# A change to a kernel

A Trainium2 kernel in Tile. Each change is traced through the code before it is run; then its result is given, and at the end why.

## The inputs

From the reference program:

~~~python
D_MODEL = 1024
BATCH = 1
SEQ = 512
DEPTH = 2
GRID_W = 64
HEAD_DIM = 64
A_HEADS = 8
A_KV_HEADS = 2
B_HEADS = 8
B_KV_HEADS = 2
C_HEADS = D_MODEL // HEAD_DIM
Q_BLOCK = 128
WINDOW = 128
NA_KH = 8
NA_KW = 16
MEM_TOKENS = 256
MEM_HEADS = 4
MEM_HEAD_DIM = D_MODEL // MEM_HEADS
D_FF = 256 * ((8 * D_MODEL // 3 + 255) // 256)
ROPE_THETA = 10000.0
LN_EPS = 1e-5
RMS_EPS = 1e-6
ALPHA = (2.0 * DEPTH) ** 0.25
BETA = (8.0 * DEPTH) ** -0.25
N_EVEN = (DEPTH + 1) // 2
N_ODD = DEPTH // 2
A_Q = A_HEADS * HEAD_DIM
A_KV = A_KV_HEADS * HEAD_DIM
B_Q = B_HEADS * HEAD_DIM
B_KV = B_KV_HEADS * HEAD_DIM
AB_IN = A_Q + 2 * A_KV + B_Q + 2 * B_KV
AB_OUT = (A_HEADS + B_HEADS) * HEAD_DIM
AB_SPLITS = [A_Q, A_Q + A_KV, A_Q + 2 * A_KV, A_Q + 2 * A_KV + B_Q, A_Q + 2 * A_KV + B_Q + B_KV]
C_WIDTH = C_HEADS * HEAD_DIM
kernel_name = "hybrid_axial_window_neighbourhood_encoder"
_drawn_inputs = setup_inputs
def setup_inputs(seed: int = 0) -> dict:
    key = jax.random.key(seed)
    ks = jax.random.split(key, 20)
    nrm = jax.random.normal
    f32 = jnp.float32
    d_sc = D_MODEL ** -0.5
    return {
        "x": nrm(ks[0], (BATCH, SEQ, D_MODEL), f32),
        "mem": nrm(ks[1], (BATCH, MEM_TOKENS, D_MODEL), f32),
        "ln_g": 1.0 + 0.02 * nrm(ks[2], (DEPTH, 4, D_MODEL), f32),
        "ln_b": 0.02 * nrm(ks[3], (DEPTH, 4, D_MODEL), f32),
        "ffn_w_gate": nrm(ks[4], (DEPTH, 2, D_MODEL, D_FF), f32) * d_sc,
        "ffn_w_up": nrm(ks[5], (DEPTH, 2, D_MODEL, D_FF), f32) * d_sc,
        "ffn_w_down": nrm(ks[6], (DEPTH, 2, D_FF, D_MODEL), f32) * (D_FF ** -0.5) * BETA,
        "ab_w_in": nrm(ks[7], (N_EVEN, D_MODEL, AB_IN), f32) * d_sc,
        "ab_w_out": nrm(ks[8], (N_EVEN, AB_OUT, D_MODEL), f32) * (AB_OUT ** -0.5) * BETA,
        "ab_q_gain": 1.0 + 0.02 * nrm(ks[9], (N_EVEN, HEAD_DIM), f32),
        "ab_k_gain": 1.0 + 0.02 * nrm(ks[10], (N_EVEN, HEAD_DIM), f32),
        "ab_sink": 0.5 * nrm(ks[11], (N_EVEN, B_HEADS), f32),
        "c_w_in": nrm(ks[12], (N_ODD, D_MODEL, 3 * C_WIDTH), f32) * d_sc,
        "c_w_out": nrm(ks[13], (N_ODD, C_WIDTH, D_MODEL), f32) * (C_WIDTH ** -0.5) * BETA,
        "c_rpb": 0.1 * nrm(ks[14], (N_ODD, C_HEADS, 2 * NA_KH - 1, 2 * NA_KW - 1), f32),
        "mem_w_q": nrm(ks[15], (DEPTH, D_MODEL, D_MODEL), f32) * d_sc,
        "mem_w_kv": nrm(ks[16], (DEPTH, D_MODEL, 2 * D_MODEL), f32) * d_sc,
        "mem_w_o": nrm(ks[17], (DEPTH, D_MODEL, D_MODEL), f32) * d_sc * BETA,
    }
def setup_inputs(seed=0):
    import zlib
    import numpy as np
    out = dict(_drawn_inputs(seed))
    spreads = {}
    factors = {'ab_q_gain': 8.0, 'ab_k_gain': 8.0, 'ab_sink': 8.0, 'c_rpb': 8.0}
    for name, (base, spread) in spreads.items():
        noise = np.random.default_rng([zlib.crc32(name.encode()), seed]).standard_normal(out[name].shape)
        drawn = base * np.exp(spread * noise) if base else spread * noise
        out[name] = __import__('jax').numpy.asarray(drawn.astype(out[name].dtype))
    for name, factor in factors.items():
        out[name] = (out[name] * factor).astype(out[name].dtype)
    return out
~~~

## The kernel

This version passes the check below. Parts that the changes do not touch are left out, as marked.

~~~python
# ... lines 1 to 3 stand in the diff
import concourse.bass as bass
import concourse.tile as tile
from concourse import mybir
from concourse._compat import with_exitstack
from concourse.masks import make_identity
F32 = mybir.dt.float32
F32R = mybir.dt.float32r
I32 = mybir.dt.int32
AF = mybir.ActivationFunctionType
ALU = mybir.AluOpType
AX = mybir.AxisListType
P = 128
D = 1024
S = 512
NT = S // P
KB = D // P
DFF = 2816
MEM = 256
GRID_W = 64
ROWS = S // GRID_W
ALPHA = 4.0 ** 0.25
LN_EPS = 1e-5
RMS_EPS = 1e-6
BIG = 1e30
C_BLOCKS = [(0, 12, 0), (12, 12, 0), (24, 16, 16), (40, 12, 32), (52, 12, 32)]
# ... lines 29 to 37 stand in the diff
        self.t2p = pool("t2p", 32)
        self.vpp = pool("vpp", 4)
        self.raw = pool("raw", 2)
        self.wp = pool("wp", 7)
        self.sm = pool("sm", 8)
        self.psp = pool("psp", 8, space=bass.MemoryType.PSUM)
        self.dram = pool("dram", 1, space=bass.MemoryType.DRAM)
        self.n = 0
# ... lines 46 to 57 stand in the diff
            nc.scalar.copy(hi, src)
            nc.vector.tensor_tensor(out=lo, in0=src, in1=hi.bitcast(F32), op=ALU.subtract)
        else:
            nc.scalar.activation(hi, src, AF.Copy, scale=scale)
            nc.vector.scalar_tensor_tensor(
                out=lo, in0=src, scalar=scale, in1=hi.bitcast(F32), op0=ALU.mult, op1=ALU.subtract
            )
    def mm3(self, ps, st, mv, first, last, **kw):
        mm = self.nc.tensor.matmul
        mm(ps, st[0], mv[0], start=first, stop=False, **kw)
        mm(ps, st[0], mv[1], start=False, stop=False, **kw)
# ... lines 69 to 83 stand in the diff
    def w_cols(self, w, c0):
        src = w[:, c0 : c0 + 256].rearrange("(k p) f -> p k f", p=P)
        return self.weights(
            [(0, P, src)], (KB, 256), [lambda r, i=i: r[:, :, i * P : (i + 1) * P] for i in range(2)]
        )
    def w_cols_k(self, w, c0):
        src = w[:, c0 : c0 + 256].rearrange("(k p) f -> p k f", p=P)
        return self.weights(
            [(0, P, src)], (KB, 256), [lambda r, i=i: r[:, 4 * i : 4 * i + 4, :] for i in range(2)]
        )
    def w_cols512(self, w, c0):
        got = []
        for q in range(2):
            src = w[q * 512 : (q + 1) * 512, c0 : c0 + 512].rearrange("(k p) f -> p k f", p=P)
            got += self.weights(
                [(0, P, src)], (4, 512), [lambda r, i=i: r[:, 2 * i : 2 * i + 2, :] for i in range(2)]
            )
        return got
    def w_rows(self, w, r0):
        src = w[r0 : r0 + 256, :].rearrange("(b p) f -> p b f", p=P)
        return self.weights([(0, P, src)], (2, D), [lambda r, i=i: r[:, i, :] for i in range(2)])
    def w_rows_pairs(self, w, r0):
        srcs = [
            (64 * s, 64 * s + 64, w[r0 + 256 * s : r0 + 256 * s + P, :].rearrange("(b p) f -> p b f", p=64))
            for s in range(2)
        ]
        return self.weights(srcs, (2, D), [lambda r, i=i: r[:, i, :] for i in range(2)])
    def rsqrt(self, half, n, tag):
        nc = self.nc
        y = self.small(n, tag + "y")
        t = self.small(n, tag + "t")
        magic = float(0x5F3759DF - (1 << 22) - (1 << 31))
        nc.vector.tensor_scalar(y.bitcast(I32), half.bitcast(I32), -0.5, magic, ALU.mult, ALU.add)
        for _ in range(3):
            if n == 1:
                nc.vector.scalar_tensor_tensor(out=t, in0=y, scalar=y, in1=half, op0=ALU.mult, op1=ALU.mult)
            else:
                nc.vector.tensor_tensor(out=t, in0=y, in1=y, op=ALU.mult)
                nc.vector.tensor_tensor(out=t, in0=t, in1=half, op=ALU.mult)
            nc.vector.scalar_tensor_tensor(out=y, in0=t, scalar=1.5, in1=y, op0=ALU.subtract, op1=ALU.mult)
        return y
# ... lines 125 to 131 stand in the diff
            if natural:
                src = ps.rearrange("p (k c r) -> p k r c", k=4, r=ROWS)
                for k in range(4):
                    hi, lo = (
                        z[:, 4 * q + k, :].rearrange("p (r c) -> p r c", r=ROWS)[:, :, 16 * t : 16 * t + 16]
                        for z in (self.xh, self.xl)
                    )
                    self.split(src[:, k], hi, lo)
            else:
                src = ps.rearrange("p (k n) -> p k n", k=4)
                hi, lo = (z[:, 4 * q : 4 * q + 4, t * P : (t + 1) * P] for z in (self.xh, self.xl))
                self.split(src, hi, lo)
    def xT(self, k, lo, hi):
        return self.xh[:, k, lo:hi], self.xl[:, k, lo:hi]
    def load_ln(self, i):
        nc = self.nc
        g, b = [], []
        for name, to in (("ln_g", g), ("ln_b", b)):
            for h in range(2):
                z = self.t2(F32)
                nc.gpsimd.dma_start(out=z, in_=self.a[name][i : i + 1, h * 512 : (h + 1) * 512].broadcast_to([P, 512]))
                to.append(z)
        return g, b
    def layer_norm(self, t, st, gb):
        nc = self.nc
        g, b = gb
        x = self.x[t]
        mv = self.small(2, "mv")
        nc.vector.bn_aggr(out=mv, in_=st)
        half = self.small(1, "lnh")
        nc.vector.tensor_scalar(half, mv[:, 1:2], LN_EPS / ALPHA**2, 0.5, ALU.add, ALU.mult)
        r = self.rsqrt(half, 1, "ln")
        for h in range(2):
            v = x[:, h * 512 : (h + 1) * 512]
            nc.vector.scalar_tensor_tensor(out=v, in0=v, scalar=mv[:, 0:1], in1=g[h], op0=ALU.subtract, op1=ALU.mult)
            nc.vector.scalar_tensor_tensor(out=v, in0=v, scalar=r, in1=b[h], op0=ALU.mult, op1=ALU.add)
    def down(self, acts, wts, coef, ln=None):
        nc = self.nc
        n = len(acts)
# ... lines 171 to 177 stand in the diff
                    self.mm3(ps, a, w, i == 0, i == n - 1)
                v = self.x[t][:, h * 512 : (h + 1) * 512]
                nc.vector.scalar_tensor_tensor(out=v, in0=ps, scalar=coef, in1=v, op0=ALU.mult, op1=ALU.add)
                if ln:
                    nc.vector.bn_stats(out=st[:, h, :], in_=v)
            if ln:
                self.layer_norm(t, st, ln["gb"])
                if ln["next"] is None:
                    dst = self.out.rearrange("(r c) d -> c r d", c=GRID_W)[16 * t : 16 * t + 16]
                    nc.sync.dma_start(out=dst, in_=self.x[t])
                else:
                    self.to_features(t, ln["next"] == "natural")
    def project(self, w, ps, lo, hi):
        for k in range(KB):
            self.mm3(ps[:, lo:hi], [z[:, k, :] for z in w], self.xT(k, lo, hi), k == 0, k == KB - 1)
    def ffn(self, i, ln_i, nxt):
        nc = self.nc
        wg, wu, wd = (self.a[n][i] for n in ("ffn_w_gate", "ffn_w_up", "ffn_w_down"))
        held, gb = [], None
        n_groups = DFF // 256
        for g in range(n_groups):
# ... lines 199 to 205 stand in the diff
                    self.project(up[b], pu, lo, hi)
                sg = self.t2(F32)
                nc.scalar.activation(sg, pg, AF.Silu)
                nc.vector.tensor_tensor(out=sg, in0=pu, in1=sg, op=ALU.mult)
                hi, lo = self.t2(), self.t2()
                self.split(sg, hi, lo)
                acts.append((hi, lo))
            held.append((g, acts))
            if g == n_groups - 2:
                gb = self.load_ln(ln_i)
                continue
            last = g == n_groups - 1
            aa, ww = [], []
            for gg, ac in held:
                aa += ac
                ww += self.w_rows(wd, 256 * gg)
# ... lines 222 to 228 stand in the diff
    def split_t2(self, ps, lo=0, hi=512, scale=None):
        h, l = self.t2(), self.t2()
        self.split(ps[:, lo:hi], h[:, lo:hi], l[:, lo:hi], scale)
        return h, l
    def softmax(self, u, rows, mn, lo, n, sums=None):
        nc = self.nc
        l = self.small(1, "l")
        nc.scalar.activation(u[:rows, :n], sums if sums is not None else u[:rows, :n], AF.Exp, bias=mn[:rows], scale=-1.0, accum_out=l[:rows])
        nc.vector.reciprocal(l[:rows], l[:rows])
        nc.vector.tensor_scalar(u[:rows, lo:n], u[:rows, lo:n], l[:rows], None, ALU.mult)
    def rope(self, src, n_heads, tab, t, dst):
        nc = self.nc
        w = n_heads * 64
        cs = tab[:, t, :].rearrange("p (z d) -> p z d", z=2)
        c = cs[:, 0:1, :].broadcast_to([P, n_heads, 64])
        tmp = self.t2(F32)
        sv = src.rearrange("p (h d) -> p h d", d=64)
        tv = tmp[:, :w].rearrange("p (h d) -> p h d", d=64)
        for half in range(2):
            s = cs[:, 1:2, half * 32 : half * 32 + 32].broadcast_to([P, n_heads, 32])
            nc.vector.tensor_tensor(
                out=tv[:, :, half * 32 : half * 32 + 32], in0=sv[:, :, 32 - half * 32 : 64 - half * 32], in1=s, op=ALU.mult
            )
        m = self.t2(F32)
        mv = m[:, :w].rearrange("p (h d) -> p h d", d=64)
        nc.vector.tensor_tensor(out=mv, in0=sv, in1=c, op=ALU.mult)
        nc.gpsimd.tensor_tensor(out=dst, in0=mv, in1=tv, op=ALU.add)
    def rms(self, ps, n_heads):
        nc = self.nc
        w = n_heads * 64
        sq = self.t2(F32)
        nc.scalar.activation(sq[:, :w], ps, AF.Square)
        half = self.small(8, "rh")[:, :n_heads]
        nc.vector.tensor_reduce(out=half, in_=sq[:, :w].rearrange("p (h d) -> p h d", d=64), axis=AX.X, op=ALU.add)
        nc.vector.tensor_scalar(half, half, 0.5 / 64, 0.5 * RMS_EPS, ALU.mult, ALU.add)
        r = self.rsqrt(half, n_heads, f"rms{n_heads}")
        nc.vector.tensor_tensor(
            out=sq[:, :w].rearrange("p (h d) -> p h d", d=64),
            in0=ps.rearrange("p (h d) -> p h d", d=64),
            in1=r.rearrange("p (h o) -> p h o", o=1).broadcast_to([P, n_heads, 64]),
            op=ALU.mult,
# ... lines 270 to 276 stand in the diff
    def mixer_ab(self, ln_i, nxt):
        nc, a = self.nc, self.a
        w_in, w_out = a["ab_w_in"], a["ab_w_out"]
        tabs = {}
        for name, gain in (("q", "ab_q_gain"), ("k", "ab_k_gain"), ("b", None)):
            tab = self.t2(F32, (P, NT, 128))
            src = a["rope_1d"] if gain is None else a["rope_2d"]
            nc.gpsimd.dma_start(out=tab, in_=src.rearrange("(t p) d -> p t d", p=P))
            if gain:
                gn = self.small(128, "gain", 1)
                nc.gpsimd.dma_start(out=gn[:, 0:64], in_=a[gain][0:1, :].broadcast_to([P, 64]))
                for h in range(2):
                    nc.gpsimd.dma_start(
                        out=gn[:, 64 + 32 * h : 96 + 32 * h],
                        in_=a[gain][0:1, 32 - 32 * h : 64 - 32 * h].broadcast_to([P, 32]),
                    )
                for t in range(NT):
                    nc.gpsimd.tensor_tensor(out=tab[:, t, :], in0=tab[:, t, :], in1=gn, op=ALU.mult)
            tabs[name] = tab
        nsink = self.small(8, "nsink", 1)
# ... lines 297 to 303 stand in the diff
                self.mm3(ps, st, mv, k == 0, k == KB - 1)
            return ps
        def pairs(z, s=None):
            v = z.rearrange("p (pr s d) -> p s pr d", s=2, d=64)
            return v if s is None else v[:, s]
        def value(ps, vp, t):
            dst = [z[:, t].rearrange("p v c -> p (v c)") for z in vp]
            for kv in range(2):
                c = slice(kv * 192, kv * 192 + 64)
                self.split(ps[:, kv * 64 : kv * 64 + 64], dst[0][:, c], dst[1][:, c])
        def queries(tiles):
            got = []
            for pr in range(4):
                ps = self.transposed([(t * P, P, tiles[t][:, pr * P : (pr + 1) * P]) for t in range(NT)])
                got.append(self.split_t2(ps, scale=-0.125))
            return got
        def keys(tile_):
            ps = self.transposed([(t * P, P, tile_[:, t * P : (t + 1) * P]) for t in range(NT)])
            return self.split_t2(ps)
        w = self.w_cols512(w_in, 0)
        qa = []
        for t in range(NT):
            ps = proj(0, t, w)
            z = self.t2(F32)
            self.rope(self.rms(ps, 8), 8, tabs["q"], t, pairs(z))
            qa.append(z)
        qa = queries(qa)
        w = self.w_cols512(w_in, 512)
        ka, va, qb = self.t2(F32), self.padded(), []
        for t in range(NT):
            ps = proj(1, t, w)
            self.rope(self.rms(ps[:, 0:128], 2), 2, tabs["k"], t, ka[:, t * P : (t + 1) * P].rearrange("p (h d) -> p h d", d=64))
            value(ps[:, 128:256], va, t)
            z = self.t2(F32)
            self.rope(ps[:, 256:512], 4, tabs["b"], t, pairs(z, 0))
            qb.append(z)
        ka = keys(ka)
        w = self.w_cols512(w_in, 1024)
        kb, vb = self.t2(F32), self.padded()
        for t in range(NT):
            ps = proj(2, t, w)
            self.rope(ps[:, 0:256], 4, tabs["b"], t, pairs(qb[t], 1))
            self.rope(ps[:, 256:384], 2, tabs["b"], t, kb[:, t * P : (t + 1) * P].rearrange("p (h d) -> p h d", d=64))
            value(ps[:, 384:512], vb, t)
        gb = None
        def output(ps, h, l):
# ... lines 350 to 356 stand in the diff
                [z[rows, t * P : (t + 1) * P] for z in q[pr]],
                [z[rows, lo : lo + n] for z in k],
                True,
                True,
            )
# ... lines 362 to 368 stand in the diff
                    ps = scores(qa, ka, pr, s, t, 0, S)
                    mn = self.small(1, "mn")
                    nc.vector.tensor_reduce(out=mn, in_=ps, axis=AX.X, op=ALU.min)
                    u = self.t2(F32)
                    self.softmax(u, P, mn, 0, S, sums=ps)
                    p.append(u)
                for kb_ in range(NT):
                    pt = self.transposed([(t * P, P, p[t][:, kb_ * P : (kb_ + 1) * P]) for t in range(NT)])
                    pt = self.split_t2(pt)
                    v = [z[:, kb_, s, :] for z in va]
                    self.mm3(po, v, pt, s == 0 and kb_ == 0, s == 1 and kb_ == NT - 1)
            h, l = self.t2(), self.t2()
            output(po, h, l)
            acts.append((h, l))
            if pr % 2:
                self.down(acts, self.w_rows_pairs(w_out, 64 * (pr - 1)), 1.0 / ALPHA)
# ... lines 385 to 391 stand in the diff
                    b0, b1 = max(t - 1, 0), min(t + 2, NT)
                    n = (b1 - b0) * P
                    ps = scores(qb, kb, pr, s, t, b0 * P, n)
                    u = self.t2(F32)
                    head = nsink[:, s * 4 + pr : s * 4 + pr + 1]
                    nc.gpsimd.tensor_copy(u[:, 0:1], head)
                    mn = self.small(1, "mn")
                    m0 = (b0 - t + 1) * P
                    nc.vector.tensor_tensor_reduce(
                        out=u[:, 1 : 1 + n], in0=ps[:, :n], in1=self.band[:, m0 : m0 + n], scale=1.0, scalar=head,
                        op0=ALU.add, op1=ALU.min, accum_out=mn,
                    )
                    self.softmax(u, P, mn, 1, 1 + n)
                    for kk in range(b0, b1):
                        p[t, kk] = u[:, 1 + (kk - b0) * P : 1 + (kk - b0 + 1) * P]
                for kk in range(NT):
                    ts = [t for t in range(NT) if (t, kk) in p]
                    lo, hi = ts[0] * P, (ts[-1] + 1) * P
                    pt = self.transposed([(t * P, P, p[t, kk]) for t in ts])
                    pt = self.split_t2(pt, lo, hi)
                    v = [z[:, kk, s, :] for z in vb]
                    self.mm3(
                        po[:, lo:hi], v, [z[:, lo:hi] for z in pt], s == 0 and kk == 0, s == 1 and kk == NT - 1,
                        skip_group_check=True,
                    )
            h, l = self.t2(), self.t2()
            output(po, h, l)
            acts.append((h, l))
            if pr % 2:
                last = pr == 3
                if last:
                    gb = self.load_ln(ln_i)
                self.down(
                    acts, self.w_rows_pairs(w_out, 512 + 64 * (pr - 1)), 1.0 / ALPHA, {"gb": gb, "next": nxt} if last else None
                )
                acts = []
    def bias_tables(self):
        g = self.a["rpb_g"]
# ... lines 430 to 436 stand in the diff
    def mixer_c(self, ln_i, nxt):
        nc, a = self.nc, self.a
        w_in, w_out = a["c_w_in"], a["c_w_out"]
        for grp in range(4):
            wq, wk = self.w_cols(w_in, 256 * grp), self.w_cols(w_in, D + 256 * grp)
            wv = self.w_cols_k(w_in, 2 * D + 256 * grp)
            cuts = [(0, 384), (384, 512)] if grp == 0 else [(0, 512)]
            qk = []
# ... lines 445 to 458 stand in the diff
                for b in range(2):
                    dst = []
                    for z in vp[b]:
                        v = z[:, t].rearrange("p v c -> p (v c)")
                        dst.append(bass.AP(v.tensor, v.offset, [list(v.ap[0]), [192, 2], [1, 64]]))
                    self.split(ps[:, b * P : (b + 1) * P].rearrange("p (v c) -> p v c", v=2), *dst)
            acts = []
            for b in range(2):
                (q, k), v = qk[b], vp[b]
                pts = []
                for s in range(2):
                    head = 4 * grp + 2 * b + s
# ... lines 471 to 477 stand in the diff
                            bias, us = self.t2(F32), self.t2(F32)
                        col = slice((i % 2) * 256, (i % 2) * 256 + 256)
                        off = (kc - qc + BIAS_L) * 8
                        nc.gpsimd.tensor_tensor(
                            out=bias[:n, col].rearrange("p (u r) -> p u r", r=8),
                            in0=self.near[:n, i, :].rearrange("p (u o) -> p u o", o=1).broadcast_to([n, 32, 8]),
# ... lines 484 to 490 stand in the diff
                            [z[rows, kc * 8 : kc * 8 + 256] for z in k],
                            True,
                            True,
                        )
                        mn = self.small(1, "mn")
                        u = us[:, col]
                        nc.vector.tensor_tensor_reduce(
                            out=u[:n], in0=ps[:n, :256], in1=bias[:n, col], scale=1.0, scalar=3e38,
                            op0=ALU.add, op1=ALU.min, accum_out=mn[:n],
                        )
                        self.softmax(u, n, mn, 0, 256)
                        for j in range(2):
                            nc.tensor.transpose(
# ... lines 504 to 510 stand in the diff
                        for j in range(2):
                            self.mm3(
                                po[:, r], [z[:, kg + j, s, :] for z in v], [z[:, r] for z in pts[s][j]],
                                s == 0 and j == 0, s == 1 and j == 1,
                            )
                acts.append(self.split_t2(po))
            last = grp == 3
            gb = self.load_ln(ln_i) if last else None
            self.down(acts, self.w_rows(w_out, 256 * grp), 1.0 / ALPHA, {"gb": gb, "next": nxt} if last else None)
    def memory(self, i, ln_i, nxt):
# ... lines 521 to 527 stand in the diff
                [(j * 256 + m * P, P, raw[:, m, (2 * kk + j) * P : (2 * kk + j + 1) * P]) for j in range(2) for m in range(2)]
            )
            mt.append(self.split_t2(ps))
# ... lines 531 to 542 stand in the diff
                        ps[:, m * 256 : m * 256 + 256], memT(k, m * P, (m + 1) * P), [z[:, k % 4, :] for z in wv[k // 4]],
                        k == 0, k == KB - 1,
                    )
            v = self.split_t2(ps)
# ... lines 547 to 559 stand in the diff
                        self.mm3(
                            ps[:, j * 256 : j * 256 + 256],
                            [z[:, t * P : (t + 1) * P] for z in q[b]],
                            [z[:, b * 256 : b * 256 + 256] for z in kt],
                            b == 0,
                            b == 1,
                        )
                mn = self.small(2, "mn2")
                nc.vector.tensor_reduce(out=mn, in_=ps.rearrange("p (j m) -> p j m", j=2), axis=AX.X, op=ALU.min)
                u = self.t2(F32)
                for j in range(2):
                    c = slice(j * 256, j * 256 + 256)
                    self.softmax(u[:, c], P, mn[:, j : j + 1], 0, 256, sums=ps[:, c])
                p.append(u)
            pts = []
            for kb in range(2):
                pt = self.transposed(
                    [(t * P, P, p[t // 2][:, (t % 2) * 256 + kb * P : (t % 2) * 256 + (kb + 1) * P]) for t in range(NT)]
                )
# ... lines 579 to 585 stand in the diff
                acts.append(self.split_t2(po))
            last = head == 3
            gb = self.load_ln(ln_i) if last else None
# ... lines 589 to 607 stand in the diff
            lambda n: (self.bias_tables(), self.mixer_ab(1, n)),
            lambda n: self.memory(0, 2, n),
            lambda n: self.ffn(1, 3, n),
            lambda n: self.ffn(2, 4, n),
            lambda n: self.mixer_c(5, n),
            lambda n: self.memory(1, 6, n),
            lambda n: self.ffn(3, 7, n),
        ]
# ... lines 616 to 621 stand in the diff
def _rope(pos, dim):
    inv = np.float32(10000.0) ** (-np.arange(0, dim, 2, dtype=np.float32) / np.float32(dim))
    return pos[:, None] * inv[None, :]
def _table(ang):
    c, s = np.cos(ang.astype(np.float64)), np.sin(ang.astype(np.float64))
    return np.concatenate([c, c, -s, s], axis=1).astype(np.float32)
def _constants():
    n = np.arange(S)
    row, col = (n // GRID_W).astype(np.float32), (n % GRID_W).astype(np.float32)
    two = np.concatenate([_rope(row, 32), _rope(col, 32)], axis=1)
    q, k = np.arange(P)[:, None], np.arange(384)[None, :] - P
    band = np.where(np.abs(k - q) <= 128, 0.0, BIG).astype(np.float32)
    near = np.full((P, 5, 32), BIG, np.float32)
    for i, (qc, w, kc) in enumerate(C_BLOCKS):
        c = qc + np.arange(P) // 8
        start = np.clip(c - 8, 0, GRID_W - 16)
        key = kc + np.arange(32)
        near[:, i, :] = np.where((key >= start[:, None]) & (key < start[:, None] + 16), 0.0, BIG)
    return {"rope_2d": _table(two), "rope_1d": _table(_rope(n.astype(np.float32), 64)), "band": band, "near": near}
def _layout(inputs):
    v = {k: np.ascontiguousarray(np.asarray(z)) for k, z in inputs.items()}
    rpb = np.pad(v["c_rpb"][0], ((0, 0), (0, 0), (BIAS_L, BIAS_R)))
    a = {
        "x": v["x"].reshape(S, D),
        "mem": v["mem"].reshape(MEM, D),
        "ln_g": v["ln_g"].reshape(8, D),
        "ln_b": v["ln_b"].reshape(8, D),
        "ffn_w_gate": v["ffn_w_gate"].reshape(4, D, DFF),
        "ffn_w_up": v["ffn_w_up"].reshape(4, D, DFF),
        "ffn_w_down": v["ffn_w_down"].reshape(4, DFF, D),
        "ab_w_in": v["ab_w_in"][0],
        "ab_w_out": v["ab_w_out"][0],
        "ab_q_gain": v["ab_q_gain"],
        "ab_k_gain": v["ab_k_gain"],
        "ab_sink": v["ab_sink"],
        "c_w_in": v["c_w_in"][0],
        "c_w_out": v["c_w_out"][0],
        "rpb_g": np.stack([rpb[:, 7 - i : 15 - i, :].transpose(0, 2, 1) for i in range(ROWS)], axis=1),
        "mem_w_q": v["mem_w_q"],
        "mem_w_kv": v["mem_w_kv"],
        "mem_w_o": v["mem_w_o"],
# ... lines 663 to 665 left out
def kernel(**inputs):
    import concourse.bacc as bacc
    from concourse.bass_utils import run_bass_kernel_spmd
    arrays = _layout(inputs)
    nc = bacc.Bacc("TRN2", target_bir_lowering=False, num_devices=1)
    a = {k: nc.dram_tensor(k, v.shape, mybir.dt.from_np(v.dtype), kind="ExternalInput").ap() for k, v in arrays.items()}
    out = nc.dram_tensor("out", (S, D), F32, kind="ExternalOutput").ap()
# ... lines 673 to 675 left out
    return r.results[0]["out"].reshape(1, S, D)
~~~

## The check

Each version is built for the chip and then run in the instruction-level simulator with its race detector on. The run must end, and the outputs must be finite and agree with the reference within bounds. A version can fail by a data race, a semaphore race, a deadlock, NaN or inf, wrong values, a read of memory that it has not written, or a refusal by the build. The simulator fills memory that was never written with NaN and refuses most reads of bytes that still belong to an earlier tile. Tile gives a tile its slot at its first write; tiles of one tag take their slots in the order in which the code first writes them, while other ready work may be reordered; a deadlock over slots is found when the kernel is built.

## Change 1, to the kernel above

~~~diff
--- before.py
+++ after.py
@@ -1,3 +1,4 @@
+import heapq
 import math
 from contextlib import ExitStack
 import numpy as np
@@ -29,9 +30,170 @@
 C_SETS = [(0, 24, 0), (24, 16, 1), (40, 24, 2)]
 BIAS_W = 52
 BIAS_L, BIAS_R = 20, 16
+class Op:
+    __slots__ = ("engine", "ns", "call", "deps", "users", "wait", "ready", "end", "allocs", "frees", "index", "rank")
+class Space:
+    def __init__(self, bufs):
+        self.free = [0.0] * bufs
+        self.queue = []
+        self.next = 0
+class Recorder:
+    def __init__(self, graph, name):
+        self.graph, self.name = graph, name
+    def __getattr__(self, method):
+        return lambda *args, **kw: self.graph.record(self.name, method, args, kw)
+class Graph:
+    LATENCY = 90.0
+    ENGINES = ("tensor", "vector", "scalar", "gpsimd", "sync")
+    def __init__(self, nc):
+        self.nc = nc
+        self.ops, self.spaces, self.tiles = [], {}, {}
+        for e in self.ENGINES:
+            setattr(self, e, Recorder(self, e))
+        self.bias = 0
+    def tile(self, pool, shape, dtype, tag, name, bufs):
+        space = self.spaces.setdefault(tag, Space(bufs))
+        t = pool.tile(shape, dtype, tag=tag, name=name, bufs=bufs)
+        key = t[:].tensor.name
+        info = {"space": space, "first": None, "uses": 0, "log": []}
+        self.tiles[key] = info
+        space.queue.append(info)
+        return t
+    @staticmethod
+    def extent(ap):
+        lo = ap.dep_tracking_offset if False else ap.offset
+        dims = [list(d) for d in ap.ap]
+        step = abs(dims[0][0]) or 1
+        p0, lo = divmod(lo, step)
+        hi = lo + sum(d[0] * (d[1] - 1) for d in dims[1:] if d[0] > 0) + 1
+        lo += sum(d[0] * (d[1] - 1) for d in dims[1:] if d[0] < 0)
+        return p0, p0 + dims[0][1], lo, hi
+    @staticmethod
+    def cost(engine, method, out, ins, kw):
+        n = 1
+        for d in (out if method != "tensor_reduce" else ins[0]).ap[1:]:
+            n *= d[1]
+        wide = any(z.space == bass.MemoryType.PSUM for z in ins + [out]) if engine != "sync" else False
+        if method == "dma_start":
+            return n * 128 * 4 / 360.0
+        if engine == "tensor":
+            return n / 2.4 + 2.5
+        if engine == "vector":
+            if method in ("tensor_copy", "tensor_scalar") and not wide:
+                n = n / 2
+            return n / 0.96 + 69
+        if engine == "scalar":
+            return n / 1.2 + (145 if wide else 187)
+        return n * (1.42 if "scalar" in method else 2.1) + 150
+    def record(self, engine, method, args, kw):
+        kw = dict(kw)
+        aps = [z for z in list(args) + list(kw.values()) if hasattr(z, "tensor")]
+        outs = [kw[k] for k in ("out", "accum_out") if k in kw]
+        if "out" not in kw:
+            outs.insert(0, args[0])
+        ins = [z for z in aps if not any(z is o for o in outs)]
+        op = Op()
+        op.engine, op.index = engine, len(self.ops)
+        op.rank = op.index + self.bias
+        op.ns = self.cost(engine, method, outs[0], ins, kw)
+        fn = getattr(getattr(self.nc, engine), method)
+        op.call = lambda: fn(*args, **kw)
+        op.deps, op.users, op.allocs, op.frees = set(), [], [], []
+        for z, writes in [(z, False) for z in ins] + [(z, True) for z in outs]:
+            info = self.tiles.get(z.tensor.name)
+            if info is None:
+                continue
+            if info["first"] is None:
+                info["first"] = op
+                op.allocs.append(info)
+            info["last"] = op
+            p0, p1, lo, hi = self.extent(z)
+            keep = []
+            for q, w, a0, a1, l, h in info["log"]:
+                over = p0 < a1 and a0 < p1 and lo < h and l < hi
+                if over and (w or writes) and q is not op:
+                    op.deps.add(q)
+                covered = writes and p0 <= a0 and a1 <= p1 and lo <= l and h <= hi
+                if not covered:
+                    keep.append((q, w, a0, a1, l, h))
+            keep.append((op, writes, p0, p1, lo, hi))
+            info["log"] = keep
+            info.setdefault("users", set()).add(op)
+        self.ops.append(op)
+    def emit(self):
+        for info in self.tiles.values():
+            info["left"] = len(info.get("users", ()))
+            for op in info.get("users", ()):
+                op.frees.append(info)
+        now = {e: 0.0 for e in self.ENGINES}
+        heaps = {e: [] for e in self.ENGINES}
+        ready = {e: [] for e in self.ENGINES}
+        for op in self.ops:
+            op.wait = len(op.deps) + len(op.allocs)
+            op.ready = 0.0
+            for d in op.deps:
+                d.users.append(op)
+        def release(op, t):
+            op.ready = max(op.ready, t)
+            op.wait -= 1
+            if op.wait == 0:
+                heapq.heappush(heaps[op.engine], (op.ready, op.rank, op.index, op))
+        def grant(space):
+            while space.next < len(space.queue) and space.free:
+                info = space.queue[space.next]
+                if info["first"] is None:
+                    space.next += 1
+                    continue
+                t = heapq.heappop(space.free)
+                space.next += 1
+                release(info["first"], t)
+        for op in self.ops:
+            if op.wait == 0:
+                heapq.heappush(heaps[op.engine], (0.0, op.rank, op.index, op))
+        for space in self.spaces.values():
+            grant(space)
+        done = 0
+        self.stats = []
+        while done < len(self.ops):
+            best = None
+            for e in self.ENGINES:
+                while heaps[e] and heaps[e][0][0] <= now[e]:
+                    _, rank, i, op = heapq.heappop(heaps[e])
+                    heapq.heappush(ready[e], (rank, i, op))
+                if ready[e]:
+                    t = now[e]
+                elif heaps[e]:
+                    t = heaps[e][0][0]
+                else:
+                    continue
+                if best is None or t < best[0]:
+                    best = (t, e)
+            assert best, "no instruction can start"
+            t, e = best
+            if not ready[e]:
+                now[e] = t
+                continue
+            _, _, op = heapq.heappop(ready[e])
+            op.call()
+            self.stats.append((e, t, op))
+            now[e] = t + op.ns
+            end = now[e] + (2000.0 if e == "sync" else 0.0)
+            done += 1
+            for u in op.users:
+                release(u, end + (self.LATENCY if e != u.engine or e != "tensor" else 0.0))
+            touched = set()
+            for info in op.frees:
+                info["left"] -= 1
+                info["at"] = max(info.get("at", 0.0), end)
+                if info["left"] == 0:
+                    heapq.heappush(info["space"].free, info["at"] + self.LATENCY)
+                    touched.add(info["space"])
+            for space in touched:
+                grant(space)
 class Kernel:
     def __init__(self, ctx, tc, a, out):
-        self.tc, self.nc, self.a, self.out = tc, tc.nc, a, out
+        self.tc, self.a, self.out = tc, a, out
+        self.nc = Graph(tc.nc)
         pool = lambda name, bufs, **kw: ctx.enter_context(tc.tile_pool(name=name, bufs=bufs, **kw))
         self.cst = pool("cst", 1)
         self.big = pool("big", 1)
@@ -46,12 +208,15 @@
     def name(self, s):
         self.n += 1
         return f"{s}_{self.n}"
+    BUFS = {"t2": 32, "raw": 2, "wh": 7, "wl": 7, "vp": 4, "a": 2, "b": 2, "d": 2, "t": 2}
+    def tile(self, pool, shape, dt, tag, bufs=None):
+        return self.nc.tile(pool, shape, dt, tag, self.name(tag), bufs or self.BUFS.get(tag, 1))
     def t2(self, dt=F32R, shape=(P, 512)):
-        return self.t2p.tile(list(shape), dt, tag="t2", name=self.name("t2"))
-    def ps(self):
-        return self.psp.tile([P, 512], F32, tag="ps", name=self.name("ps"))
+        return self.tile(self.t2p, list(shape), dt, "t2")
+    def ps(self, tag):
+        return self.tile(self.psp, [P, 512], F32, tag)
     def small(self, n, tag, bufs=8):
-        return self.sm.tile([P, n], F32, tag=tag, name=self.name(tag), bufs=bufs)
+        return self.tile(self.sm, [P, n], F32, tag, bufs)
     def split(self, src, hi, lo, scale=None):
         nc = self.nc
         if scale is None:
@@ -69,15 +234,15 @@
         mm(ps, st[1], mv[0], start=False, stop=last, **kw)
     def weights(self, srcs, shape, pieces):
         nc = self.nc
-        raw = self.raw.tile([P, *shape], F32, tag="raw", name=self.name("raw"))
+        raw = self.tile(self.raw, [P, *shape], F32, "raw")
         for lo, hi, src in srcs:
             nc.sync.dma_start(out=raw[lo:hi], in_=src)
         got = []
         for piece in pieces:
             v = piece(raw)
             shp = list(v.shape)
-            wh = self.wp.tile(shp, F32R, tag="wh", name=self.name("wh"))
-            wl = self.wp.tile(shp, F32R, tag="wl", name=self.name("wl"))
+            wh = self.tile(self.wp, shp, F32R, "wh")
+            wl = self.tile(self.wp, shp, F32R, "wl")
             self.split(v, wh, wl)
             got.append((wh, wl))
         return got
@@ -125,7 +290,7 @@
     def to_features(self, t, natural):
         nc = self.nc
         for q in range(2):
-            ps = self.ps()
+            ps = self.ps("t")
             for k in range(4):
                 kb = 4 * q + k
                 nc.tensor.transpose(ps[:, k * P : (k + 1) * P], self.x[t][:, kb * P : (kb + 1) * P], self.ident)
@@ -171,7 +336,7 @@
         for t in range(NT):
             st = self.small(12, "bn").rearrange("p (h s) -> p h s", h=2) if ln else None
             for h in range(2):
-                ps = self.ps()
+                ps = self.ps("d")
                 for i in range(n):
                     a = [z[:, t * P : (t + 1) * P] for z in acts[i]]
                     w = [z[:, h * 512 : (h + 1) * 512] for z in wts[i]]
@@ -199,7 +364,7 @@
             gate, up = self.w_cols(wg, 256 * g), self.w_cols(wu, 256 * g)
             acts = []
             for b in range(2):
-                pg, pu = self.ps(), self.ps()
+                pg, pu = self.ps("a"), self.ps("b")
                 cuts = [(0, 384), (384, 512)] if g == 0 and b == 0 else [(0, 512)]
                 for lo, hi in cuts:
                     self.project(gate[b], pg, lo, hi)
@@ -222,7 +387,7 @@
             held = []
             self.down(aa, ww, 0.5 / ALPHA, {"gb": gb, "next": nxt} if last else None)
     def transposed(self, parts):
-        ps = self.ps()
+        ps = self.ps("t")
         for lo, n, src in parts:
             self.nc.tensor.transpose(ps[:, lo : lo + n], src, self.ident[:n, :n])
         return ps
@@ -270,7 +435,7 @@
         )
         return sq[:, :w]
     def padded(self):
-        tiles = [self.vpp.tile([P, NT, 2, P], F32R, tag="vp", name=self.name("vp")) for _ in range(2)]
+        tiles = [self.tile(self.vpp, [P, NT, 2, P], F32R, "vp") for _ in range(2)]
         for z in tiles:
             self.nc.gpsimd.memset(z.bitcast(F32), 0.0)
         return tiles
@@ -297,7 +462,7 @@
         nc.gpsimd.dma_start(out=nsink, in_=a["ab_sink"][0:1, :].broadcast_to([P, 8]))
         nc.vector.tensor_scalar(nsink, nsink, -1.0, None, ALU.mult)
         def proj(cg, t, w):
-            ps = self.ps()
+            ps = self.ps("a")
             for k in range(KB):
                 st = self.xT(k, t * P, (t + 1) * P)
                 mv = [z[:, k % 2, :] for z in w[k // 2]]
@@ -350,7 +515,7 @@
             src = ps.rearrange("p (r c) -> p c r", r=ROWS)
             self.split(src, *(z.rearrange("p (c r) -> p c r", r=ROWS) for z in (h, l)))
         def scores(q, k, pr, s, t, lo, n):
-            ps = self.ps()
+            ps = self.ps("b")
             rows = slice(64 * s, 64 * s + 64)
             self.mm3(
                 ps[:, :n],
@@ -362,7 +527,7 @@
             return ps
         acts = []
         for pr in range(4):
-            po = self.ps()
+            po = self.ps("d")
             for s in range(2):
                 p = []
                 for t in range(NT):
@@ -385,7 +550,7 @@
                 acts = []
         qb, kb = queries(qb), keys(kb)
         for pr in range(4):
-            po = self.ps()
+            po = self.ps("d")
             for s in range(2):
                 p = {}
                 for t in range(NT):
@@ -430,7 +595,7 @@
         row = ROWS * (BIAS_L + BIAS_R + 31)
         self.bias = []
         for head in range(16):
-            z = self.dram.tile([P, BIAS_W * ROWS], F32, tag=f"bias{head}", name=f"bias{head}")
+            z = self.tile(self.dram, [P, BIAS_W * ROWS], F32, f"bias{head}")
             src = bass.AP(g.tensor, g.offset + head * ROWS * row + 15 * ROWS, [[row, ROWS], [-ROWS, 16], [1, BIAS_W * ROWS]])
             self.nc.gpsimd.dma_start(out=z.rearrange("(c r) f -> r c f", r=ROWS), in_=src)
             self.bias.append(z)
@@ -445,14 +610,14 @@
             for b in range(2):
                 both = []
                 for w, scale in ((wq, -0.125), (wk, None)):
-                    ps = self.ps()
+                    ps = self.ps("a")
                     for lo, hi in cuts:
                         self.project(w[b], ps, lo, hi)
                     both.append(self.split_t2(ps, scale=scale))
                 qk.append(both)
             vp = [self.padded() for _ in range(2)]
             for t in range(NT):
-                ps = self.ps()
+                ps = self.ps("a")
                 for k in range(KB):
                     mv = [z[:, k % 4, :] for z in wv[k // 4]]
                     self.mm3(ps[:, :256], self.xT(k, t * P, (t + 1) * P), mv, k == 0, k == KB - 1)
@@ -471,7 +636,7 @@
                     rows = slice(64 * s, 64 * s + 64)
                     table = self.t2(F32)
                     nc.gpsimd.dma_start(out=table[:, : BIAS_W * 8], in_=self.bias[head])
-                    banks = [self.ps(), self.ps()]
+                    banks = [self.ps("t"), self.ps("t")]
                     for i, (qc, w, kc) in enumerate(C_BLOCKS):
                         n = w * ROWS
                         if i % 2 == 0:
@@ -484,7 +649,7 @@
                             in1=table[:n, off : off + 256].rearrange("p (u r) -> p u r", r=8),
                             op=ALU.subtract,
                         )
-                        ps = self.ps()
+                        ps = self.ps("b")
                         self.mm3(
                             ps[:n, :256],
                             [z[rows, qc * 8 : qc * 8 + n] for z in q],
@@ -504,7 +669,7 @@
                                 banks[j][:, qc * 8 : qc * 8 + n], u[:n, j * P : (j + 1) * P], self.ident[:n, :n]
                             )
                     pts.append([self.split_t2(bank) for bank in banks])
-                po = self.ps()
+                po = self.ps("d")
                 for c0, w, kg in C_SETS:
                     r = slice(c0 * 8, (c0 + w) * 8)
                     for s in range(2):
@@ -521,7 +686,7 @@
         nc, a = self.nc, self.a
         w_q, w_kv, w_o = a["mem_w_q"][i], a["mem_w_kv"][i], a["mem_w_o"][i]
         mt = []
-        raw = self.raw.tile([P, 2, D], F32, tag="raw", name=self.name("raw"))
+        raw = self.tile(self.raw, [P, 2, D], F32, "raw")
         nc.sync.dma_start(out=raw, in_=a["mem"].rearrange("(m p) d -> p m d", p=P))
         for kk in range(4):
             ps = self.transposed(
@@ -531,12 +696,12 @@
         memT = lambda k, lo, hi: [z[:, (k % 2) * 256 + lo : (k % 2) * 256 + hi] for z in mt[k // 2]]
         for head in range(4):
             wk, wv = self.w_cols(w_kv, 256 * head), self.w_cols_k(w_kv, D + 256 * head)
-            ps = self.ps()
+            ps = self.ps("a")
             for b in range(2):
                 for k in range(KB):
                     self.mm3(ps[:, b * 256 : b * 256 + 256], [z[:, k, :] for z in wk[b]], memT(k, 0, 256), k == 0, k == KB - 1)
             kt = self.split_t2(ps)
-            ps = self.ps()
+            ps = self.ps("a")
             for m in range(2):
                 for k in range(KB):
                     self.mm3(
@@ -547,13 +712,13 @@
             wq = self.w_cols(w_q, 256 * head)
             q = []
             for b in range(2):
-                ps = self.ps()
+                ps = self.ps("a")
                 for lo, hi in [(0, 384), (384, 512)] if head == 0 else [(0, 512)]:
                     self.project(wq[b], ps, lo, hi)
                 q.append(self.split_t2(ps, scale=-1.0 / 16))
             p = []
             for tt in range(2):
-                ps = self.ps()
+                ps = self.ps("b")
                 for j in range(2):
                     t = 2 * tt + j
                     for b in range(2):
@@ -579,7 +744,7 @@
                 pts.append(self.split_t2(pt))
             acts = []
             for db in range(2):
-                po = self.ps()
+                po = self.ps("d")
                 for kb in range(2):
                     c = kb * 256 + db * P
                     self.mm3(po, [z[:, c : c + P] for z in v], pts[kb], kb == 0, kb == 1)
@@ -589,19 +754,19 @@
             self.down(acts, self.w_rows(w_o, 256 * head), 1.0 / ALPHA, {"gb": gb, "next": nxt} if last else None)
     def run(self, phases=8):
         nc, a = self.nc, self.a
-        self.ident = self.cst.tile([P, P], F32, tag="ident", name="ident")
-        make_identity(nc, self.ident)
-        self.xh = self.big.tile([P, KB, S], F32R, tag="xh", name="xh")
-        self.xl = self.big.tile([P, KB, S], F32R, tag="xl", name="xl")
+        self.ident = self.tile(self.cst, [P, P], F32, "ident")
+        make_identity(self.tc.nc, self.ident)
+        self.xh = self.tile(self.big, [P, KB, S], F32R, "xh")
+        self.xl = self.tile(self.big, [P, KB, S], F32R, "xl")
         self.x = []
         for t in range(NT):
-            z = self.big.tile([P, D], F32, tag=f"x{t}", name=f"x{t}")
+            z = self.tile(self.big, [P, D], F32, f"x{t}")
             nc.sync.dma_start(out=z, in_=a["x"].rearrange("(r c) d -> c r d", c=GRID_W)[16 * t : 16 * t + 16])
             self.x.append(z)
             self.to_features(t, False)
-        self.band = self.cst.tile([P, 384], F32, tag="band", name="band")
+        self.band = self.tile(self.cst, [P, 384], F32, "band")
         nc.gpsimd.dma_start(out=self.band, in_=a["band"])
-        self.near = self.cst.tile([P, 5, 32], F32, tag="near", name="near")
+        self.near = self.tile(self.cst, [P, 5, 32], F32, "near")
         nc.gpsimd.dma_start(out=self.near, in_=a["near"])
         steps = [
             lambda n: self.ffn(0, 0, n),
@@ -616,6 +781,7 @@
         follow = ["natural"] + ["columns"] * 7
         for i in range(phases):
             steps[i](None if i == phases - 1 else follow[i])
+        nc.emit()
 @with_exitstack
 def tile_encoder(ctx: ExitStack, tc: tile.TileContext, a: dict, out: bass.AP, phases=8):
     Kernel(ctx, tc, a, out).run(phases)
~~~

### Trace

1. The hunks in order.
   - Import: `heapq` is added.
   - New classes: `Graph`, `Recorder`, `Space` and `Op` record every engine call. `emit` list-schedules them and issues the real calls in the computed order.
   - `Kernel.__init__`: `self.nc` becomes `Graph(tc.nc)`.
   - Helpers: `tile`, `t2`, `ps(tag)` and `small` go through `Graph.tile`. PSUM tag `ps` with 8 buffers becomes `a`, `b`, `d`, `t` with 2 each.
   - `weights`, `padded`, `memory` and `bias_tables`: tiles of tags `raw`, `wh`, `wl`, `vp` and `bias{head}` go through the same helper.
   - PSUM users: `to_features`, `transposed` and `banks` take `t`. `down` and every `po` take `d`. `pg`, `proj`, the q/k/v projections and memory take `a`. `pu`, `scores` and the other score tiles take `b`.
   - `run`: `make_identity(self.tc.nc, ...)` stays direct, and `nc.emit()` closes the run.

2. PSUM space: four tags of 2 buffers, each [128, 512] fp32 (2 KiB, one bank), make 8 banks, the full PSUM. SBUF buffer counts stay at 32, 2, 7, 7 and 4 with the same shapes. No growth.

3. Can the FIFO grant stall? `space.queue.append(info)` happens at the tile() call, so a tile counts from its declaration. The lowest-index unfinished op can start if, in program order, fewer than `bufs` earlier tiles of its tag are still live.
   - `t`: `banks = [self.ps("t"), self.ps("t")]` is 2, and no other `t` tile appears before `split_t2(bank)`.
   - `a` and `b`: one live at a time. `d`: `po` is read by `output` or `split_t2` before `down` takes its own.
   - `vp`: two `padded()` calls make 4 of 4.
   - `t2` in `mixer_c`: 8 for qk, 1 table, 2 for bias/us, 8 for pts and 4 acts make 23 of 32. In `mixer_ab`: q 8, k 2, qb 4, kb 1, p 4, pt 2 and acts up to 4 make 25.

   The assert "no instruction can start" does not fire on these counts. The emitted order keeps live tiles within `bufs`, so it is also a feasible first-write order for the real pool.

4. Are data dependences kept? `record` logs a hull per access and adds `op.deps.add(q)` on overlap when either side writes. For the SBUF and PSUM tiles a hull can only enlarge an overlap. An entry dropped as `covered` was overlapped by a write, so the writer already depends on it and later readers inherit that order. The DRAM bias write through `"(c r) f -> r c f"` gives partition range 0..8 and columns 0..50336. The later whole read gives 0..128 and 0..416. They overlap and are ordered. True element overlaps are therefore safe.

5. Is `ident` written before its first read? `make_identity` is issued while recording, before any call in `emit`, so the transposes follow it. `accum_out` is placed in `outs`, and `matmul` and `transpose` take `args[0]` as output. These close.

6. What about hazards that are not element overlaps? The Trainium skill (PSUM) states that a matmul with `first_mm` clears the written bits of the whole 2 KiB bank on the quadrants it writes. A second group opened in that bank makes the first group's next matmul overwrite its partial sum, with no error raised. Does `Graph` order two groups of disjoint columns in one bank? The test is `over = p0 < a1 and a0 < p1 and lo < h and l < hi`. For columns 0..192 against 192..320, `192 < 192` is false, so no edge exists. Only the ready time and `rank` keep them apart.

7. First place, the first `ffn` with g = 0, b = 0: cuts (0, 384) and (384, 512) both land in `pg`. Each product is (wh, xh), (wh, xl), (wl, xh).
   - In the graph's clock the x DMAs cost 1024·512/360 = 1456 ns each, the fourth ending near 5.8 µs plus 2 µs. The gate `raw` costs 2913 ns and arrives near 10.7 µs. The features of t = 3 are ready at about 10 µs.
   - `wh` is a scalar copy of 1024 elements, 1040 ns, ready near 11.9 µs. `wl` is a vector subtract that waits for `wh` and takes 1136 ns, ready near 13.1 µs.
   - From 11.9 µs the tensor engine issues (wh, xh) and (wh, xl) of columns 0..384, about 162 ns each. The third needs `wl` and is not ready.
   - The next ready op is (wh, xh) of columns 384..512 with `start=True`. It has no edge to the first group, so it is called.

   The bank's bits are cleared, and at 13.1 µs (wl, xh) of columns 0..384 overwrites instead of adding. The main product for k = 0 is lost.

8. Those times are estimates, so a second place with less dependence on them: `mixer_c`, `for c0, w, kg in C_SETS`, with columns 0..192, 192..320 and 320..512 of one `po`.
   - Each set runs s = 0 (j = 0, 1), then s = 1. Every s = 0 matmul needs `pts[0]`; s = 1 needs `pts[1]`, produced after another five score blocks, softmaxes and transposes.
   - A `d` bank is available when earlier users finish, and once `pts[0]` exists, set 0 issues its s = 0 products and stalls.
   - Set 1's s = 0 op with `start=True` is ready and has no edge to set 0, so it goes next, then set 2's.
   - When `pts[1]` arrives, set 0's s = 1 op finds its bits cleared and overwrites.

   `z[:, kg + j, s, :]` is padded with zeros for the other head, so overwriting turns head s = 0's half into zeros. Every head pair is exposed.

9. Does anything downstream restore the order? `op.call()` issues the matmuls to Tile in the computed order, so Tile sees the interleaved sequence as the program. Its tracking orders accesses but does not regroup accumulations. Matmuls complete in issue order on the tensor engine (Trainium skill, TensorE), so the cleared bits take effect exactly as emitted.

10. Other split banks: memory's `ps[:, b * 256 : ...]` and score halves have the same missing edge. The window `po` does not, because its ranges 0..256, 0..384, 128..512 and 256..512 overlap in a chain from the single start. Whether the group check, hinted at by `skip_group_check`, refuses interleaved groups is not shown.

11. Weighing: slots, space and element dependences close. The missing bank-wide edge lets a second start into an open accumulation group, in the first FFN by the cost model and in `mixer_c` by data readiness. The result is finite sums with lost terms. The forecast is wrong values, with a refusal of interleaved groups as the lesser possibility.

Verdict before the run: it gives wrong values (chance of passing: 5 in 100).

### Result

The version deadlocked.

~~~text
DeadlockException: Deadlock detected!
Tile gain_424_508 (needed by I-4586, InstDMACopy from kernel.py::100) is waiting for a slot of tag 'gain' of pool 'sm' (bufs=1); all of that tag's slots are held by gain_422_506.
Tile vp_2235_2319 (needed by I-7090, InstMemset from kernel.py::100) is waiting for a slot of tag 'vp' of pool 'vpp' (bufs=4); all of that tag's slots are held by vp_492_576, vp_493_577, vp_548_632, vp_549_633.
Tile raw_56_140 (needed by I-3835, InstDMACopy from kernel.py::100) is waiting for a slot of tag 'raw' of pool 'raw' (bufs=2); all of that tag's slots are held by raw_688_772, raw_819_903.
If the tiles on a line above must be live at the same time, raise bufs= for their tag or give some of them another tag.
  line 839, in kernel: with tile.TileContext(nc) as tc:
~~~

## Trying a fix

Tag `raw` (bufs=2) is held by raw_688 and raw_819 while the earlier raw_56 waits. Both belong to `w_rows_pairs`, which fills one tile by two DMAs on disjoint partitions. `record` appends only the first access to `op.allocs`; disjoint extents give the second DMA no edge, so `op.wait` is 0 and `emit` issues it before the FIFO grant. `gn` does the same with columns 64 to 128: gain_424 is written early, while gain_422 (bufs=1) still awaits its multiplies. The vp_2235 line, with four earlier `vp` holders, follows from the stall. Every later access must depend on `info["first"]`; an edge in `record` covers all tags. The same overlap test also misses bank-wide PSUM state, as steps 6 and 8 hold, so PSUM accesses need the whole bank as extent.

~~~diff
--- before.py
+++ after.py
@@ -107,6 +107,10 @@
                 info["first"] = op
                 op.allocs.append(info)
+            elif info["first"] is not op:
+                op.deps.add(info["first"])
             info["last"] = op
             p0, p1, lo, hi = self.extent(z)
+            if z.space == bass.MemoryType.PSUM:
+                p0, p1, lo, hi = 0, P, 0, 512
             keep = []
             for q, w, a0, a1, l, h in info["log"]:
~~~

No access can now precede the grant of its tile, so the emitted first writes follow each FIFO and older users come first. Whole-bank extents keep accumulation groups in program order. All new edges point backwards in recording order and a self-edge is excluded, so no cycle arises; slot totals are unchanged. The remaining risk is a live count in `emit` or a dependence hidden by an access pattern, and neither is visible in the printed counts. Chance of passing: 77 in 100.

The patched version passed the check.

The run confirms that both hunks together pass; neither was tested alone, and the patched version was not run on a chip. The patch cures the slot fault but adds more order than needed. "Every later access must depend on `info["first"]`" is too strong: waiting for the grant suffices. "PSUM accesses need the whole bank as extent" is too: edges at each `start` matmul would do. In the computed order the second of two disjoint writes of one tile now comes after the first, which the slots alone do not require. The clause "the emitted first writes follow each FIFO" is not exact: only the grants follow it. Tiles that hold grants together may be first written in another order, and that is safe because `emit` grants no more than `bufs` of them at once.

## Why change 1 failed

The rule, from the code and the message, is that Tile gives slots in issued first-write order, so every user of a tile has to follow its grant. Before the change the calls reached Tile in code order, which protected these lines. The second rule is that a `start` matmul clears a whole bank's bits on its quadrants, so it has to follow the open group there; code order ensured that too.

On a chip. The build stops while the instructions are being ordered, so no program exists and nothing reaches a chip.

The trace in hindsight. Step 3 went wrong. It asserted "The emitted order keeps live tiles within `bufs`" after counting live tiles in program order, assuming that every access waits for the grant. `release(info["first"], t)` and `len(op.allocs)` show that only one op does. Asking of any tile with two disjoint writers what holds back the second would have shown it. The internal assert that step 3 weighs indeed did not fire; Tile's own slot check did. Step 11's statement that slots close repeats the error, so its forecast of wrong values missed the deadlock at the build.

The second fault, in steps 6 to 8, is real in the code: disjoint column groups of one bank had no edge. The patched version lacks it, since its PSUM extents cover the bank. The failing version never ran, so what it would give is not shown.

To carry over. When a change adds its own scheduler above Tile, check that every access of a tile, not only the first recorded one, waits for the slot grant. Try it on tiles filled by several disjoint writes.
